# A change to a kernel

A Trainium2 kernel in Tile for eight cores. Each change is traced through the code before it is run; then its result is given, and at the end why.

## The inputs

From the reference program:

~~~python
D_MODEL = 1024
BATCH = 1
SEQ = 128
DEPTH = 2
DEC_BATCH = 1
DEC_SEQ = 512
PAST_LEN = 128
GRID_W = 64
MIX_WIDTH = D_MODEL
A_WIDTH = MIX_WIDTH // 2
A_HEADS = 4
A_DV = A_WIDTH // A_HEADS
A_DK = A_DV
QK = A_HEADS * A_DK
CONV_K = 3
DELTA_CHUNK = 64
B_WIDTH = MIX_WIDTH // 4
B_GROUPS = 4
B_GC = B_WIDTH // B_GROUPS
SGU_CHUNK = 128
C_WIDTH = MIX_WIDTH - A_WIDTH - B_WIDTH
POOL_WINDOWS = (2, 4, 8, 16)
C_GC = C_WIDTH // len(POOL_WINDOWS)
IN_SPLITS = (QK, QK, A_WIDTH, A_WIDTH, 2 * A_HEADS, 2 * A_HEADS, B_WIDTH, B_WIDTH, C_WIDTH)
IN_COLS = sum(IN_SPLITS)
FF_HIDDEN = ((8 * D_MODEL // 3 + 255) // 256) * 256
N_MOD = 6
EPS = 1e-6
kernel_name = 'hybrid_delta_sgu_pool_dit_step'
_first_inputs = setup_float32
_narrow_inputs = setup_float32
~~~

The reference program's inputs, by name, type and shape, before any split over the cores:

~~~text
x_prompt: bfloat16 [1, 128, 1024]
x_sample: bfloat16 [1, 512, 1024]
state_delta: bfloat16 [1, 2, 2, 4, 128, 128]
c: bfloat16 [1, 1024]
c_ctx: bfloat16 [1024]
w_in: bfloat16 [2, 1024, 2832]
conv_w: bfloat16 [2, 3, 1536]
a_log: bfloat16 [2, 2, 4]
dt_bias: bfloat16 [2, 2, 4]
delta_norm_g: bfloat16 [2, 128]
sgu_norm_g: bfloat16 [2, 256]
w_spatial: bfloat16 [2, 4, 128, 128]
b_spatial: bfloat16 [2, 4, 128]
w_pool: bfloat16 [2, 4, 64, 64]
pool_scale: bfloat16 [2, 256]
w_out: bfloat16 [2, 1024, 1024]
norm1_g: bfloat16 [2, 1024]
norm2_g: bfloat16 [2, 1024]
w_mod: bfloat16 [2, 1024, 6144]
b_mod: bfloat16 [2, 6144]
w_gu: bfloat16 [2, 1024, 5632]
w_down: bfloat16 [2, 2816, 1024]
norm_f: bfloat16 [1024]
~~~

## The kernel

This version passes the check below. Parts that the changes do not touch are left out, as marked.

~~~python
import numpy as np
import ml_dtypes
from concourse import mybir, bass
BF = mybir.dt.bfloat16
F32 = mybir.dt.float32
AF = mybir.ActivationFunctionType
ALU = mybir.AluOpType
AX = mybir.AxisListType
GRP = [list(range(8))]
EPS = 1e-6
NEG = -30000.0
QE = 0.128
NSLAB = 10
NMID = 6
NWARM = 8
def input_shard_spec():
    a8 = ("core_a", "core_b", "hbm")
    hd = ("core_a", "core_b")
    return {
        "x_prompt": (None, a8, None),
        "x_sample": (None, a8, None),
        "state_delta": (None, None, "hbm", hd, None, None),
        "w_down": (None, a8, None),
        "w_spatial": (None, hd, None, None),
        "b_spatial": (None, hd, None),
        "w_pool": (None, hd, None, "hbm"),
        "norm1_g": (None, a8),
        "norm2_g": (None, a8),
        "pool_scale": (None, a8),
        "sgu_norm_g": (None, a8),
        "a_log": (None, "hbm", hd),
        "dt_bias": (None, "hbm", hd),
    }
# ... lines 34 to 61 left out
def kernel(tc, ins, outs):
    nc = tc.nc
    V, A, G, T, SP = nc.vector, nc.scalar, nc.gpsimd, nc.tensor, nc.sync
# ... lines 65 to 77 left out
    with ExitStack() as es:
        P = es.enter_context(tc.sbuf_pool(name="persist", bufs=1))
        W2 = es.enter_context(tc.sbuf_pool(name="work", bufs=2))
        W1 = es.enter_context(tc.sbuf_pool(name="work1", bufs=1))
        WM = es.enter_context(tc.sbuf_pool(name="wmods", bufs=NSLAB))
        PB = es.enter_context(tc.psum_pool(name="pbig", bufs=2))
        PS = es.enter_context(tc.psum_pool(name="psm", bufs=4))
        def big(nm):
            return PB.tile([128, 1024], F32, name=nm, tag="big")
        def sm(nm):
            return PS.tile([128, 512], F32, name=nm, tag="sm")
        def pt(shape, dt, nm, tag=None):
            return P.tile(shape, dt, name=nm, tag=tag or nm)
        def regs(eng):
            p = eng.partition_id()
            return eng.snap(p), eng.snap(p // 2), eng.snap(p % 2)
# ... lines 94 to 100 left out
        I = Iw[:]
# ... lines 102 to 105 left out
        def nml(l):
            return cd[:, 384 + (l - 1) * 64:384 + l * 64]
# ... lines 108 to 114 left out
        wi = pt([128, 8, 688], BF, "wi", "wi")
# ... lines 116 to 120 left out
        chain_ = [None]
        def act(*a, **kw):
            return chained(lambda: A.activation(*a, **kw))
        def chained(f):
            if chain_[0] is None:
                i = f()
            else:
                with tc.issue_after(chain_[0]):
                    i = f()
            chain_[0] = i.ins
            return i
        def expset():
            chained(lambda: A.preload_act_table_set("natural_log_exp_and_others"))
        def siluset():
            chained(lambda: A.preload_act_table_set("silu_and_others"))
        SP.dma_start(out=stA[0:8, :], in_=ins["c"][0].rearrange("(a b) -> a b", b=128))
        SP.dma_start(out=stA[8:16, :], in_=ins["c_ctx"][:].rearrange("(a b) -> a b", b=128))
        A.dma_start(out=Iw[:], in_=id_d[:, :])
        A.dma_start(out=xl[0:64, :], in_=ins["x_sample"][0])
        A.dma_start(out=xl[64:80, :], in_=ins["x_prompt"][0])
        A.dma_start(out=pec[:], in_=col_d[:, :])
        def load_mod(l, j, gate=None):
            dst = WM.tile([128, 8, 128], BF, name="wmod", tag="wmod")
            if gate is not None:
                gate(dst[:, 0, 0:1])
            wv = ins["w_mod"][l].rearrange("(k p) (j n) -> j p k n", p=128, n=1024)
            SP.dma_start(out=dst[:], in_=wv[j][:, :, ds(pid * 128, 128)])
            return dst
        bmv = ins["b_mod"][:, :].rearrange("l (j b p) -> (l j) b p", b=8, p=128)
        SP.dma_start(out=stA[16:28, :], in_=bmv[:, ds(pid, 1), :].rearrange("a b p -> a (b p)"))
        G.dma_start(out=stA[28:30, :], in_=ins["norm1_g"][:, :])
        G.dma_start(out=stA[30:32, :], in_=ins["norm2_g"][:, :])
# ... lines 153 to 160 left out
        JJ = pt([128, 2, 128], BF, "JJ")
        G.dma_start(out=cd[:], in_=cdir_d[:, :])
        G.dma_start(out=adt[:, 0:2], in_=ins["a_log"][:, :, :].flatten().partition_broadcast(128))
        G.dma_start(out=adt[:, 2:4], in_=ins["dt_bias"][:, :, :].flatten().partition_broadcast(128))
        G.dma_start(out=stB[0:8, :], in_=ins["norm_f"][:].rearrange("(a b) -> a b", b=128))
        G.dma_start(out=stB[26:28, :], in_=ins["delta_norm_g"][:, :])
        G.dma_start(out=stB[28:30, 32:64], in_=ins["pool_scale"][:, :])
        G.dma_start(out=stB[28:30, 96:128], in_=ins["pool_scale"][:, :])
        G.dma_start(out=stB[30:32, :], in_=ins["b_spatial"][:, 0, :])
# ... lines 170 to 175 left out
        def wi_load(w, l, which):
            wv = ins["w_in"][l].rearrange("(k p) n -> p k n", p=128)
            cols = {
                "g": [(512, 16, 2048)],
                "q": [(0, 128, hh * 128)],
                "k": [(128, 128, 512 + hh * 128)],
                "v": [(256, 128, 1024 + hh * 128)],
                "z": [(384, 128, 1536 + hh * 128)],
                "t": [(528, 32, 2320 + pid * 32), (560, 32, 2320 + oth * 32), (592, 32, 2064 + pid * 32), (624, 64, 2576 + hh * 64)],
            }[which]
            for o, n, c in cols:
                SP.dma_start(out=w[:, :, o:o + n], in_=wv[:, :, c:c + n] if isinstance(c, int) else wv[:, :, ds(c, n)])
# ... lines 188 to 191 left out
        SP.dma_start(out=poolm[:], in_=pool_d[ds(hh, 1), :, :].rearrange("a p n -> (a p) n"))
        def xchg(o, i, **kw):
            xchgs([(o, i)], **kw)
        def xchgs(pairs, **kw):
            with tc.collective(replica_groups=GRP, shared_outs=[o for o, _ in pairs], sems=1) as cc:
                (recv,) = cc.sems
                inc = 0
                for o, i in pairs:
                    inc += cc.remote_dma_broadcast_einops(o, i, remote_sem=recv, **kw)
                cc.wait_inc(recv, inc, acquire=[o for o, _ in pairs])
        def xchgs_each(items):
            with tc.collective(replica_groups=GRP, shared_outs=[o for o, _, _ in items], sems=len(items)) as cc:
                incs = [cc.remote_dma_broadcast_einops(o, i, remote_sem=cc.sems[n], **kw) for n, (o, i, kw) in enumerate(items)]
                for n, (o, _, _) in enumerate(items):
                    cc.wait_inc(cc.sems[n], incs[n], acquire=[o])
        def pair(nm):
            return big(nm)
        def blk(ps, f):
            o = (f // 4) * 512 + (f % 4) * 80
            return ps[:, o:o + 80]
        def half(ps, h_):
            return ps[:, h_ * 512:h_ * 512 + 320].rearrange("p (f n) -> p f n", n=80)
        pst = sm("pst")
# ... lines 215 to 220 left out
        xf = pt([128, 8, 80], F32, "xf")
# ... lines 222 to 227 left out
        A.copy(xf[:, 4:8, 64:80], half(px, 1)[:, :, 64:80])
        def modmm(ps, o, w):
            for k in range(8):
                T.matmul(ps[:, o:o + 2], lhsT=w[:, k, :], rhs=cs[:, k, :], start=(k == 0), stop=(k == 7))
        pm = sm("pm0")
# ... lines 233 to 245 left out
        MA = pt([128, 8, 4], F32, "MA")
        xchg(MA[:], ma[:].rearrange("p a b -> p (a b)"), repeat="R p f -> S p R f")
        def full(src, nm, pool=None):
            t = (pool or W1).tile([128, 8, 80], F32, name=nm, tag=nm)
            G.tensor_copy(t[:, :, 0:64], src[:, :, 0:1].to_broadcast([128, 8, 64]))
            G.tensor_copy(t[:, :, 64:80], src[:, :, 1:2].to_broadcast([128, 8, 16]))
            return t
        def rstd(nm):
            sq = W1.tile([128, 8, 80], BF, name="sqx", tag="sqx")
            pss = sm("pss")
            for h_ in range(2):
                A.activation(sq[:, h_ * 4:h_ * 4 + 4, :], xf[:, h_ * 4:h_ * 4 + 4, :], AF.Square)
            for f in range(8):
                lastpe[0] = T.matmul(pss[:, 0:80], lhsT=ones[:], rhs=sq[:, f, :], start=(f == 0), stop=(f == 7)).ins
            r = W2.tile([128, 80], F32, name="r" + nm, tag="r")
            act(r[:], pss[:, 0:80], AF.Ln, bias=epc[:, 0:1], scale=1.0 / 1024)
            act(r[:], r[:], AF.Exp, scale=-0.5)
            return r
        def r8k(tl):
            return tl[:].rearrange("p k (r n) -> p k r n", r=8)
        def xs(XA_, k):
            return XA_[k // 4][0][:, k % 4, :]
        def xp(XA_, k):
            return XA_[k // 4][1][:, k % 4, :]
        def h_tiles():
            return [(W2.tile([128, 4, 64], BF, name=f"hs{i}", tag=f"hs{i}"), W2.tile([128, 4, 16], BF, name=f"hp{i}", tag=f"hp{i}")) for i in range(2)]
        def send(nm, hh_):
            XA = [(pt([128, 4, 512], BF, f"XS{i}{nm}", f"XS{i}"), pt([128, 4, 128], BF, f"XP{i}{nm}", f"XP{i}")) for i in range(2)]
            aps = [[t[:] for t in x] for x in XA]
            with tc.collective(replica_groups=GRP, shared_outs=aps[0] + aps[1], sems=2) as cc:
                incs = []
                for i in range(2):
                    incs.append(sum(cc.remote_dma_broadcast_einops(r8k(XA[i][j]), hh_[i][j][:], remote_sem=cc.sems[i], repeat="R p k f -> S p k R f") for j in range(2)))
                for i in range(2):
                    cc.wait_inc(cc.sems[i], incs[i], acquire=aps[i])
            warm(hh_[1][0])
            return XA
        def warm(dep):
            pwm = sm("pwm")
            with tc.issue_after(lastpe[0]):
                for _ in range(NWARM):
                    T.matmul(pwm[:], lhsT=dep[:].rearrange("p k n -> p (k n)")[:, 0:128], rhs=zer[:], start=True, stop=True)
        lastpe = [None]
        zer = pt([128, 512], BF, "zer")
        V.memset(zer[:], 0.0)
        def send_h(nm, afull, sfull):
            r = rstd(nm)
            xa = W1.tile([128, 8, 80], F32, name="xa", tag="xa")
            V.tensor_tensor(xa[:], xf[:], afull[:], ALU.mult)
            hh_ = h_tiles()
            for i in range(2):
                k_ = slice(i * 4, i * 4 + 4)
                V.tensor_tensor(xa[:, k_], xa[:, k_], r[:].unsqueeze(1).to_broadcast([128, 4, 80]), ALU.mult)
                V.tensor_tensor(hh_[i][0][:], xa[:, k_, 0:64], sfull[:, k_, 0:64], ALU.add)
                V.tensor_tensor(hh_[i][1][:], xa[:, k_, 64:80], sfull[:, k_, 64:80], ALU.add)
            return send(nm, hh_)
        def add_x(gf, srcs, base=None):
            tmp = W1.tile([128, 8, 80], F32, name="xtmp", tag="xtmp")
            for h_ in range(2):
                s_ = slice(h_ * 4, h_ * 4 + 4)
                V.tensor_tensor(tmp[:, s_, :], srcs[h_], gf[:, s_, :], ALU.mult)
                V.tensor_tensor(xf[:, s_, :], (base or xf)[:, s_, :], tmp[:, s_, :], ALU.add)
        def r8(ap):
            return ap.rearrange("p (r n) -> p r n", r=8)
        def proj(ps, w, c0, c1, XA_, ks=range(8)):
            n = c1 - c0
            for k in ks:
                T.matmul(ps[0:n, 0:512], lhsT=w[:, k, c0:c1], rhs=xs(XA_, k), start=(k == 0), stop=(k == 7))
                T.matmul(ps[0:n, 512:640], lhsT=w[:, k, c0:c1], rhs=xp(XA_, k), start=(k == 0), stop=(k == 7))
        Hn = [pt([128, 5, 128], BF, f"H{l}") for l in range(1, 7)]
        for l in range(6):
            V.memset(Hn[l][:], 0.0)
        epz = pt([128, 8, 2, 80], BF, "epz")
        ep1 = pt([128, 8, 80], BF, "ep1")
        ysd = pt([128, 5, 128], BF, "ysd")
        V.memset(ysd[:], 0.0)
        stp = pt([128, 2, 128], BF, "stp")
        r = rstd("a0")
        xr = W1.tile([128, 8, 80], F32, name="xa", tag="xa")
        V.tensor_tensor(xr[:], xf[:], r[:].unsqueeze(1).to_broadcast([128, 8, 80]), ALU.mult)
        hh_ = h_tiles()
        for i in range(2):
            k_ = slice(i * 4, i * 4 + 4)
            for s_, n0, n1 in ((0, 0, 64), (1, 64, 80)):
                n = n1 - n0
                E = V if s_ == 0 else G
                E.tensor_tensor(xr[:, k_, n0:n1], xr[:, k_, n0:n1], MA[:, k_, s_:s_ + 1].to_broadcast([128, 4, n]), ALU.mult)
                hlast = E.tensor_tensor(hh_[i][s_][:], xr[:, k_, n0:n1], MA[:, k_, 2 + s_:3 + s_].to_broadcast([128, 4, n]), ALU.add)
                if s_ == 0:
                    hs_last = hlast
        pst2 = sm("pst2")
# ... lines 337 to 353 left out
        def diags(l):
            with tc.issue_after(hs_last.ins):
                for c in (1, 0, 2):
                    for t in range(3):
                        V.tensor_scalar(dg[:, l * 9 + c * 3 + t, :], I, tap[:, c * 2 + l, t:t + 1], None, ALU.mult)
        def gate_w(l, w):
            g_ = pt([128, 8, 2], BF, f"gw{l}", "gw")
            v_ = w[:, :, 512:528].rearrange("p k (g i) -> p k g i", i=8)[:, :, :, ds(gi, 1)].rearrange("p k g i -> p k (g i)")
            for c, m in ((0, -1.0), (1, 1.0)):
                V.tensor_scalar(g_[:, :, c], v_[:, :, c], m, None, ALU.mult)
            return g_
        gw = gate_w(0, wi)
# ... lines 366 to 369 left out
        XA = send("a0", hh_)
        diags(0)
        gate = pt([128, 1], BF, "gate")
        G.tensor_copy(gate[:], XA[1][1][:, 0, 0:1])
        def after(dst):
            G.tensor_copy(dst, gate[0:dst.shape[0], :])
        for o in (256, 384, 528, 560, 592, 624):
# ... lines 377 to 380 left out
        G.dma_start(out=sng[:], in_=ins["sgu_norm_g"][:, :].flatten().partition_broadcast(128))
        G.dma_start(out=wsp[:], in_=ins["w_spatial"][:, 0].rearrange("l t s -> t l s"))
        G.dma_start(out=wpl[:], in_=ins["w_pool"][:, 0].rearrange("l c d -> c l d"))
        G.dma_start(out=s0[:], in_=ins["state_delta"][0, :, 0, 0].rearrange("l k e -> k l e"))
        def load_wo(l):
            wov = ins["w_out"][l]
            a_ = pt([128, 4, 1024], BF, f"woA{l}", "woA")
            b_ = pt([128, 4, 1024], BF, f"woB{l}", "woB")
            after(a_[:, 0, 0:1])
            after(b_[:, 0, 0:1])
            for d_ in range(2):
                for i_, r0 in enumerate((512, 768)):
                    o_ = d_ * 64 + i_ * 32
                    SP.dma_start(out=b_[o_:o_ + 32], in_=wov[r0:r0 + 256, :].rearrange("(h d p) n -> d p h n", d=2, p=32)[d_])
            SP.dma_start(out=a_[:], in_=wov[0:512, :].rearrange("(r p) n -> p r n", p=128))
            return a_, b_
        def load_gu(l):
            gv = ins["w_gu"][l].rearrange("(k p) n -> p k n", p=128)
            g_ = pt([128, 8, 704], BF, f"wg{l}", "wg")
            after(g_[:, 0, 0:1])
            after(g_[:, 0, 352:353])
            SP.dma_start(out=g_[:, :, 0:352], in_=gv[:, :, ds(pid * 352, 352)])
            SP.dma_start(out=g_[:, :, 352:704], in_=gv[:, :, ds(2816 + pid * 352, 352)])
            return g_
        def load_down(l):
            d_ = pt([128, 3, 1024], BF, f"wd{l}", "wd")
            after(d_[:, 0, 0:1])
            after(d_[0:96, 2, 0:1])
            SP.dma_start(out=d_[:, 0:2, :], in_=ins["w_down"][l][0:256, :].rearrange("(k p) n -> p k n", p=128))
            SP.dma_start(out=d_[0:96, 2, :], in_=ins["w_down"][l][256:352, :])
            return d_
        def late_consts():
            diags(1)
            sgh = pt([128, 64], F32, "sgh")
            V.tensor_scalar(sgh[:], sng[:], 0.5, None, ALU.mult)
            bsh = pt([128, 2], F32, "bsh")
            V.tensor_scalar(bsh[:], pv[:, 30:32], 0.5, None, ALU.mult)
            pws = sm("pws")
            for l in range(2):
                T.matmul(pws[:, l * 128:(l + 1) * 128], lhsT=wsp[:, l, :], rhs=I, start=True, stop=True)
            wsT = pt([128, 2, 128], BF, "wsT")
            V.tensor_copy(wsT[:], pws[:, 0:256].rearrange("p (l n) -> p l n", l=2))
            wp2 = pt([64, 2, 128], BF, "wp2")
            V.memset(wp2[:], 0.0)
            for d_ in range(2):
                V.tensor_scalar(wp2[:, :, d_ * 64 + 32:d_ * 64 + 64], wpl[:], dm[0:64, d_:d_ + 1], None, ALU.mult)
            return sgh, bsh, wsT, wp2
        LATE = [(0, j) for j in range(2, 6)] + [(1, j) for j in range(6)]
        slabs = [load_mod(l_, j, after) for l_, j in LATE[:4]]
        wo = load_wo(0)
        wgd = [load_gu(0), None]
        mhalf = pt([128, 5], F32, "mhalf")
        V.memset(mhalf[:], -0.5)
        GR = ((0, 3), (3, 5))
        a2a = dict(rearrange="R p S f -> S p R f")
        gather = dict(repeat="R p f -> S p R f")
        def mods(l, pm, o):
            modmm(pm, o * 2, slabs[l * 4 + o])
        def mods_out(l, pm):
            n, b0 = (4, 0) if l == 0 else (6, 4)
            m = pt([128, n, 2], F32, f"ml{l}")
            V.tensor_tensor(m[:], pm[:, 0:2 * n].rearrange("p (a s) -> p a s", s=2), mb_[:, b0:b0 + n].unsqueeze(2).to_broadcast([128, n, 2]), ALU.add)
            V.tensor_tensor(m[:], m[:], mg_[:, b0:b0 + n].unsqueeze(2).to_broadcast([128, n, 2]), ALU.mult)
            ML_ = pt([128, 8, 2 * n], F32, f"ML{l}")
            return ML_[:], m[:].rearrange("p a b -> p (a b)"), gather
        def mixer(l, w, gw, XA_):
            with tc.manual_schedule(engines={mybir.EngineType.PE, mybir.EngineType.Activation, mybir.EngineType.DVE}):
                return mixer_body(l, w, gw, XA_)
        def mixer_body(l, w, gw, XA_):
            sgh, bsh, wsT, wp2 = late
            def u5(ap):
                return ap.rearrange("p (u n) -> p u n", n=128)
            qts = {}
            def sel_a(c, ps, parts=(0, 1)):
                if c not in qts:
                    qts[c] = W2.tile([128, 640], BF, name="qt", tag="qt")
                for i in parts:
                    o, n = ((0, 512), (512, 128))[i]
                    A.activation(qts[c][:, o:o + n], ps[:, o:o + n], AF.Identity, scale=dm[:, 0:1])
            def sel_v(c, ps, parts=(0, 1)):
                for i in parts:
                    if i == 0:
                        V.scalar_tensor_tensor(qf[c][:, 1:513], ps[:, 511::-1], dm[:, 1:2], qts[c][:, 0:512], ALU.mult, ALU.add)
                    else:
                        V.scalar_tensor_tensor(qf[c][:, 515:643], ps[:, 639:511:-1], dm[:, 1:2], qts[c][:, 512:640], ALU.mult, ALU.add)
            def conv_feat(c, pc, tps=range(3)):
                for tp_ in tps:
                    D = dg[:, l * 9 + c * 3 + tp_, :]
                    T.matmul(pc[:, 0:512], lhsT=D, rhs=qf[c][:, tp_:tp_ + 512], start=(tp_ == 0), stop=(tp_ == 2))
                    T.matmul(pc[:, 512:640], lhsT=D, rhs=qf[c][:, 514 + tp_:514 + tp_ + 128], start=(tp_ == 0), stop=(tp_ == 2))
            def conv_tok(c, pc, t):
                o = t * 128 if t < 4 else 514
                for tp_ in range(3):
                    T.matmul(pc[:, t * 128:(t + 1) * 128], lhsT=qf[c][:, o + tp_:o + tp_ + 128], rhs=dg[:, l * 9 + c * 3 + tp_, :],
                             start=(tp_ == 0), stop=(tp_ == 2))
            def pj(ps, c, k0, k1):
                proj(ps, w, c * 128, c * 128 + 128, XA_, range(k0, k1))
            def lhx(t, k):
                return xs(XA_, k)[:, t * 128:(t + 1) * 128] if t < 4 else xp(XA_, k)
            tm = pt([128, 5, 160], F32, "tm")
            xz = pt([128, 8, 320], BF, "xz", "dp0")
            for i in range(2):
                V.tensor_copy(xz[:, i * 4:i * 4 + 4, 0:256], XA_[i][0][:, :, ds(vhf * 256, 256)])
                V.tensor_copy(xz[:, i * 4:i * 4 + 4, 256:320], XA_[i][1][:, :, ds(vhf * 64, 64)])
            psk = big("psk")
            pj(psk, 1, 0, 8)
# ... lines 487 to 490 left out
            for t in range(5):
                for k in range(8):
                    T.matmul(pgt[:, t * 2:t * 2 + 2], lhsT=lhx(t, k), rhs=gw[:, k, :], start=(k == 0), stop=(k == 7))
            gt = W2.tile([128, 2, 5], F32, name="gt", tag="gt")
            V.tensor_tensor(gt[:], pgt[:, 0:10].rearrange("p (t g) -> p g t", g=2), dtb[:, l, :].unsqueeze(2).to_broadcast([128, 2, 5]), ALU.add)
            ab = W2.tile([128, 2, 5], F32, name="ab", tag="ab")
            V.scalar_tensor_tensor(ab[:], gt[:], -1.0, gt[:], ALU.mult, ALU.max)
            sel_v(1, psk, (1,))
            act(ab[:], ab[:], AF.Exp, scale=-1.0)
            act(ab[:], ab[:], AF.Ln, bias=1.0)
            siluset()
            psq = big("psq")
# ... lines 503 to 505 left out
            hl_ = W2.tile([128, 2, 2, 5], BF, name="hl", tag="hl")
# ... lines 507 to 521 left out
            ghl = W2.tile([128, 2, 5], BF, name="ghl", tag="ghl")
            V.tensor_copy(ghl[:], gf4[:, :, 1, :])
            lb = W2.tile([128, 2, 5], F32, name="lb", tag="lb")
# ... lines 525 to 532 left out
            gcs = W2.tile([128, 2, 5], F32, name="gcs", tag="gcs")
            V.tensor_copy(gcs[:], pgc[:, 0:10].rearrange("p (a t) -> p a t", t=5))
            ex = W2.tile([128, 3, 5], F32, name="ex", tag="ex")
            V.tensor_tensor(ex[:, 1, :], gcs[:, 1], gcs[:, 0], ALU.subtract)
            sqk = W1.tile([128, 640], BF, name="sqk", tag="sqk")
            V.tensor_tensor(sqk[:], kc[:], kc[:], ALU.mult)
            qraw = W1.tile([128, 640], BF, name="qraw", tag="qraw")
            V.tensor_copy(qraw[:], psq[:, 0:640])
            pEs = [sm("pEA"), sm("pEB")]
            def cu(ps, u):
                g = 0 if u < 3 else 1
                o = (u - GR[g][0]) * 128
                return ps[g][:, o:o + 128]
            def decay_mm(g):
                u0, u1 = GR[g]
                T.matmul(u5(pEs[g][:, 0:(u1 - u0) * 128]), lhsT=I, rhs=mneg.unsqueeze(1).to_broadcast([128, u1 - u0, 128]), start=True, stop=False)
                for u in range(u0, u1):
                    for hl in range(2):
                        T.matmul(cu(pEs, u), lhsT=ghl[:, hl, u:u + 1].to_broadcast([128, 128]), rhs=tri, start=False, stop=(hl == 1 and u == u1 - 1))
# ... lines 552 to 559 left out
            lnn = W2.tile([128, 5], F32, name="lnn", tag="lnn")
            lcj = W2.tile([128, 2, 5], F32, name="lcj", tag="lcj")
# ... lines 562 to 583 left out
            rn0 = W2.tile([128, 5], F32, name="rn0", tag="rn0")
# ... lines 585 to 588 left out
            X = pt([128, 5, 128], BF, "X")
            U = pt([128, 5, 128], BF, "U")
            TT = pt([128, 5, 128], BF, "TT")
# ... lines 592 to 610 left out
            for o, n, f0, f1 in ((1, 512, 511, None), (515, 128, 639, 511)):
                q0 = W1.tile([128, n], BF, name=f"q0{n}", tag=f"q0{n}")
                G.tensor_scalar(q0[:], qraw[:, o - 1 if n == 512 else 512:640 if n == 128 else 512], dm[:, 0:1], None, ALU.mult)
                q1 = W1.tile([128, n], BF, name=f"q1{n}", tag=f"q1{n}")
# ... lines 615 to 617 left out
            g1 = W1.tile([128, 5, 96], F32, name="g1", tag="g1")
            th = W1.tile([128, 5, 96], F32, name="th", tag="th")
            s2 = W1.tile([128, 5, 64], F32, name="s2", tag="s2")
            gl = pt([128, 5, 96], F32, "gl")
            vn = W1.tile([128, 5, 32], BF, name="vn", tag="vn")
# ... lines 623 to 625 left out
            def tk(t):
                o = t * 160 if t < 3 else 512 + (t - 3) * 160
                return res["ptk"][:, o:o + 160]
            def tok(t, k0, k1):
                if t == 0 and k0 == 0:
                    res["ptk"] = big("ptk")
                for k in range(k0, k1):
                    T.matmul(tk(t), lhsT=lhx(t, k), rhs=w[:, k, 528:688], start=(k == 0), stop=(k == 7))
            def tok_out(t0, t1):
                o = t0 * 160 if t0 < 3 else 512 + (t0 - 3) * 160
                A.copy(tm[:, t0:t1, :], res["ptk"][:, o:o + (t1 - t0) * 160].rearrange("p (t c) -> p t c", c=160))
            def v_conv(t):
                if t == 0:
                    res["pcv"] = big("pcv")
                conv_tok(2, res["pcv"], t)
            def v_silu():
                act(vtm0[:], u5(res["pcv"][:, 0:640]), AF.Silu)
                G.tensor_tensor(vtm[:], vtm0[:], rn0[:].unsqueeze(2).to_broadcast([128, 5, 128]), ALU.mult)
            def selv(i):
                o, n = ((0, 256), (256, 256), (512, 128))[i]
                if i < 2:
                    V.scalar_tensor_tensor(qf[2][:, 1 + o:1 + o + n], psv[:, 511 - o:(511 - o - n if o == 0 else None):-1], dm[:, 1:2], qts[2][:, o:o + n], ALU.mult, ALU.add)
                else:
                    sel_v(2, psv, (1,))
            def gelu_sq(t0, t1):
                A.activation(g1[:, t0:t1], tm[:, t0:t1, 0:96], AF.Square, scale=0.044715 ** 0.5)
            def gelu_arg(t0, t1):
                V.scalar_tensor_tensor(g1[:, t0:t1], g1[:, t0:t1], 1.0, tm[:, t0:t1, 0:96], ALU.add, ALU.mult)
            def gelu_tanh(t0, t1):
                act(th[:, t0:t1], g1[:, t0:t1], AF.Tanh, scale=0.7978845608028654)
            def gelu_out(t0, t1):
                V.scalar_tensor_tensor(gl[:, t0:t1], th[:, t0:t1], 1.0, tm[:, t0:t1, 0:96], ALU.add, ALU.mult)
            def gelu_s2(t0, t1):
                A.activation(s2[:, t0:t1], gl[:, t0:t1, 0:64], AF.Square)
            gls = W1.tile([128, 5, 32], F32, name="gls", tag="gls")
            glm = W1.tile([128, 5, 2, 32], F32, name="glm", tag="glm")
            def sgu_norm():
                rv = W2.tile([128, 5], F32, name="rv", tag="rv")
                V.tensor_reduce(rv[:], s2[:], axis=AX.X, op=ALU.add)
                V.tensor_scalar(rv[:], rv[:], 1.0 / 64, 4 * EPS, ALU.mult, ALU.add)
                G.tensor_tensor(gls[:], gl[:, :, 0:32], sgh[:, l * 32:(l + 1) * 32].unsqueeze(1).to_broadcast([128, 5, 32]), ALU.mult)
                G.tensor_tensor(rv[:], rv[:], mhalf[:], ALU.pow)
                G.tensor_tensor(vn[:], gls[:], rv[:].unsqueeze(2).to_broadcast([128, 5, 32]), ALU.mult)
                G.tensor_tensor(glm[:], gl[:, :, 64:96].unsqueeze(2).to_broadcast([128, 5, 2, 32]), dm[:].unsqueeze(1).unsqueeze(3).to_broadcast([128, 5, 2, 32]), ALU.mult)
            def z_mm(k0, k1):
                if k0 == 0:
                    res["psz"] = big("psz")
                for k in range(k0, k1):
                    T.matmul(res["psz"][:, 0:320], lhsT=w[:, k, 384:512], rhs=xz[:, k, :], start=(k == 0), stop=(k == 7))
            def z_out():
                for lo, n, o in ((0, 64, 0), (64, 16, 256)):
                    act(epz[:, :, 0, lo:lo + n].rearrange("p (a r) n -> p a r n", a=2),
                        res["psz"][:, o:o + 4 * n].rearrange("p (r n) -> p r n", r=4).unsqueeze(1).to_broadcast([128, 2, 4, n]), AF.Silu)
            def pool_in():
                ppb = W1.tile([128, 5, 64], BF, name="ppb", tag="ppb")
                G.tensor_copy(ppb[:], tm[:, :, 96:160])
                res["ppb"] = ppb
            def cross_mm():
                res["pA"] = sm("pA")
                for t in range(3):
                    T.matmul(res["pA"][:, t * 128:(t + 1) * 128], lhsT=kc[:, (t + 1) * 128:(t + 2) * 128], rhs=kc[:, t * 128:(t + 1) * 128], start=True, stop=True)
            def cross_out():
                for t in range(3):
                    A.activation(Am[:, t, :], res["pA"][:, t * 128:(t + 1) * 128], AF.Identity, scale=ex[:, 0, t + 1:t + 2])
            L = lambda f, *a: (lambda: f(*a))
# ... lines 691 to 697 left out
            def run(d, lv):
                for f in d[lv]:
                    f()
            def hcs(tl, b, sel, u0, u1):
                return tl[:, u0:u1].rearrange("p u (g two b) -> p u g two b", two=2, b=b)[:, :, :, sel, :]
            def hc1(tl, u, b, sel):
                return tl[:, u, :].rearrange("p (g two b) -> p g two b", two=2, b=b)[:, :, sel, :]
            for lv in range(1, 7):
                b = 1 << lv
                ng = 64 // b
                h_ = Hn[lv - 1]
                def pvw(ps, g, o):
                    u0, u1 = GR[g]
                    return ps[:, o:o + (u1 - u0) * 64].rearrange("p (u g b) -> p u g b", u=u1 - u0, b=b)
                def pv1(ps, g, o, u):
                    o += (u - GR[g][0]) * 64
                    return ps[:, o:o + 64].rearrange("p (g b) -> p g b", b=b)
# ... lines 715 to 739 left out
            def acc(o, lhsT, rhs):
                return T.matmul(o, lhsT=lhsT, rhs=rhs, start=False, stop=True, skip_group_check=True)
            nx1 = W2.tile([128, 5], F32, name="nx1", tag="nx1")
            G.tensor_scalar(nx1[:], ex[:, 1, :], -1.0, None, ALU.mult)
            S = s0[:, l, :]
# ... lines 745 to 749 left out
            def wta(t):
                V.tensor_scalar(wTa[:, t, :], pw[:, t * 128:(t + 1) * 128], ex[:, 2, t - 1:t], -1.0, ALU.mult, ALU.mult)
# ... lines 752 to 755 left out
            pd = W1.tile([64, 640], BF, name="pd", tag="pd")
            A.copy(pd[:], ppl[0:64, 0:640])
            pzt = sm("pzt")
            def pz(i):
                return pzt[:, i * 128:(i + 1) * 128]
# ... lines 761 to 772 left out
            def vstep(i):
                vt = pt([128, 128], BF, f"vt{i}")
                V.tensor_copy(vt[:], pz(i))
                vts.append(vt)
            def gstep(i):
                acc(pz(i + 1), Gm[:, i, :], vts[i][:])
                pS = sm("pS")
                T.matmul(pS[:, 0:128], lhsT=kd[:, i, :], rhs=vts[i][:], start=True, stop=True)
                return pS
            def state(i, pS):
                Sn = pt([128, 128], BF, f"S{i}")
                V.scalar_tensor_tensor(Sn[:], Ss[i], ex[:, 2, i:i + 1], pS[:, 0:128], ALU.mult, ALU.add)
                Ss.append(Sn[:])
# ... lines 786 to 805 left out
            vtp = W2.tile([128, 128], BF, name="vtp", tag="vtp")
# ... lines 807 to 830 left out
            def o_mm(i):
                T.matmul(oreg[i], lhsT=Ss[i], rhs=qd[:, i * 128:(i + 1) * 128], start=True, stop=False)
                T.matmul(oreg[i], lhsT=vts[i][:], rhs=qkd[:, i, :], start=False, stop=True)
            op = pt([128, 8, 80], BF, "op")
            opv = op[:, :, 0:64].rearrange("p (u r) n -> p u r n", r=2)
            otp = W1.tile([128, 128], BF, name="otp", tag="otp")
            otA = W1.tile([128, 256], BF, name="otA", tag="otA")
            otB = W1.tile([128, 256], BF, name="otB", tag="otB")
            def flip(ps, nat, u_lo, u_hi):
                rev = ps[:, 255::-1]
                for j, u in enumerate((u_lo, u_hi)):
                    V.scalar_tensor_tensor(opv[:, u], rev[:, j * 128:(j + 1) * 128].rearrange("p (r n) -> p r n", r=2), dm[:, 1:2],
                                           nat[:, j * 128:(j + 1) * 128].rearrange("p (r n) -> p r n", r=2), ALU.mult, ALU.add)
# ... lines 844 to 864 left out
            for t in range(5):
                acc(pY[:, t * 128:(t + 1) * 128], ysd[:, t, :], I)
            A.activation(ep1[:, :, 0:64], r8(pY[:, 0:512]), AF.Identity, scale=pv[:, 28 + l:29 + l])
            A.activation(ep1[:, :, 64:80], r8(pY[:, 512:640]), AF.Identity, scale=pv[:, 28 + l:29 + l])
            A.copy(stp[:, l, :], pSp[:, 128:256])
            expset()
            if l == 0:
                pm = sm("pm1")
                for o in range(4):
                    mods(0, pm, o)
                mitem = mods_out(0, pm)
            EZ = pt([128, 8, 160], BF, "EZ")
            E1 = pt([128, 8, 80], BF, "E1")
            OA = pt([128, 8, 80], BF, "OA")
            items = [(EZ[:], epz[:].rearrange("p s a n -> p s (a n)"), a2a), (OA[:], op[:], a2a), (E1[:], ep1[:], a2a)]
            if l == 0:
                items.append(mitem)
            else:
                sta = pt([128, 8, 256], BF, "sta", "dp0")
                items.append((sta[:], stp[:].rearrange("p l e -> p (l e)"), gather))
            xchgs_each(items)
            pwm = sm("pwm")
            for _ in range(NMID):
                T.matmul(pwm[:], lhsT=I, rhs=zer[:], start=True, stop=True)
            if l == 0:
                MLs[0] = mitem[0]
                G.tensor_copy(gate[:], E1[:, 0, 0:1])
                slabs.extend(load_mod(l_, j, after) for l_, j in LATE[4:])
                wgd[1] = load_down(0)
            gcol = full(MLs[0][:, :, 0:2] if l == 0 else MLs[1][:, :, 4:6], "gf", W2)
            if l == 1:
                for l_ in range(2):
                    for d_ in range(2):
                        SP.dma_start(out=outs[2][0, l_, d_].rearrange("h k e -> k h e"),
                                     in_=sta[:].rearrange("p (h d) f -> p h d f", d=2)[:, :, d_, l_ * 128:(l_ + 1) * 128])
            ezv = EZ[:].rearrange("p (h d) n -> p h d n", d=2)
            e1v = E1[:].rearrange("p (h d) n -> p h d n", d=2)
            oav = OA[:].rearrange("p (h d) n -> p h d n", d=2)
            po = sm("po")
            os_ = W1.tile([128, 4, 80], BF, name="os", tag="os")
            V.tensor_tensor(os_[:], oav[:, :, 0, :], oav[:, :, 1, :], ALU.add)
            so = W1.tile([128, 4, 80], BF, name="so", tag="so")
            A.activation(so[:], os_[:], AF.Square, scale=1.0 / QE)
            T.matmul(po[:, 0:320].rearrange("p (h n) -> p h n", h=4), lhsT=ones[:], rhs=ezv[:, :, 0, 80:160], start=True, stop=False, skip_group_check=True)
            T.matmul(po[:, 0:320], lhsT=ones[:], rhs=so[:].rearrange("p h n -> p (h n)"), start=False, stop=True, skip_group_check=True)
            ro = W1.tile([128, 4, 80], F32, name="ro", tag="ro")
            act(ro[:], po[:, 0:320].rearrange("p (h n) -> p h n", h=4), AF.Ln, bias=epo[:, 0:1], scale=QE * QE / 128)
            act(ro[:], ro[:], AF.Exp, scale=-0.5)
            og = W1.tile([128, 4, 80], F32, name="og", tag="og")
            V.tensor_tensor(og[:].unsqueeze(2), os_[:].unsqueeze(2), ezv[:, :, ds(vq, 1), 0:80], ALU.mult)
            eb = W1.tile([128, 4, 80], BF, name="eb", tag="eb")
            V.tensor_tensor(eb[:], e1v[:, :, 0], e1v[:, :, 1], ALU.add)
            yh = W1.tile([128, 4, 80], BF, name="yh", tag="yh")
            V.scalar_tensor_tensor(yh[:], og[:], pv[:, 26 + l:27 + l], ro[:], ALU.mult, ALU.mult)
            pmx = pair("pmx")
            for f in range(8):
                for h_ in range(4):
                    T.matmul(blk(pmx, f), lhsT=wo[1][:, h_, f * 128:(f + 1) * 128], rhs=eb[:, h_, :], start=(f % 4 == 0 and h_ == 0), stop=True, skip_group_check=True)
            for f in range(8):
                for h_ in range(4):
                    acc(blk(pmx, f), wo[0][:, h_, f * 128:(f + 1) * 128], yh[:, h_, :])
            add_x(gcol, [half(pmx, 0), half(pmx, 1)])
        def ffn(XA_, wgd_, gc):
            g_, d_ = wgd_
            acts = []
            for j, (c0, n) in enumerate(((0, 128), (128, 128), (256, 96))):
                pg = big("pg")
                pu = big("pu")
                if j == 0:
                    for ks in (range(4), range(4, 8)):
                        proj(pg, g_, c0, c0 + n, XA_, ks)
                        proj(pu, g_, 352 + c0, 352 + c0 + n, XA_, ks)
                else:
                    proj(pg, g_, c0, c0 + n, XA_)
                    proj(pu, g_, 352 + c0, 352 + c0 + n, XA_)
                sg = W2.tile([128, 640], BF, name="sg", tag="sg")
                act(sg[0:n, :], pg[0:n, 0:640], AF.Silu)
                ac = pt([128, 640], BF, f"ac{j}")
                V.tensor_tensor(ac[0:n, :], pu[0:n, 0:640], sg[0:n, :], ALU.mult)
                acts.append((ac, n))
            expset()
            drs = []
            for h_ in range(2):
                dp = pt([128, 8, 320], BF, f"dp{h_}")
                for q_ in range(4):
                    f = h_ * 4 + q_
                    pdn = big("pdn")
                    for k, (ac, n) in enumerate(acts):
                        T.matmul(pdn[:, 0:512], lhsT=d_[0:n, k, f * 128:(f + 1) * 128], rhs=ac[0:n, 0:512], start=(k == 0), stop=(k == 2))
                        T.matmul(pdn[:, 512:640], lhsT=d_[0:n, k, f * 128:(f + 1) * 128], rhs=ac[0:n, 512:640], start=(k == 0), stop=(k == 2))
                    o0 = q_ * 80
                    if q_ % 2 == 0:
                        A.activation(dp[:, :, o0:o0 + 64], r8(pdn[:, 0:512]), AF.Identity, scale=gc[:, f, 0:1])
                        V.tensor_scalar(dp[:, :, o0 + 64:o0 + 80], r8(pdn[:, 512:640]), gc[:, f, 1:2], None, ALU.mult)
                    else:
                        V.tensor_scalar(dp[:, :, o0:o0 + 64], r8(pdn[:, 0:512]), gc[:, f, 0:1], None, ALU.mult)
                        A.activation(dp[:, :, o0 + 64:o0 + 80], r8(pdn[:, 512:640]), AF.Identity, scale=gc[:, f, 1:2])
                dr = pt([128, 8, 320], BF, f"dr{h_}", f"XS{h_}")
                xchg(dr[:], dp[:], rearrange="R p S f -> S p R f")
                drs.append(dr)
            psu = pair("psu")
            for h_ in range(2):
                for R_ in range(8):
                    T.matmul(psu[:, h_ * 512:h_ * 512 + 320], lhsT=I, rhs=drs[h_][:, R_, :], start=(R_ == 0), stop=(R_ == 7))
            for h_ in range(2):
                s_ = slice(h_ * 4, h_ * 4 + 4)
                V.tensor_tensor(xf[:, s_, :], xf[:, s_, :], half(psu, h_), ALU.add)
        MLs = [None, None]
        late = None
        for l in range(2):
            if l == 0:
                late = late_consts()
            mixer(l, wi if l == 0 else wi1, gw, XA)
            M, o = MLs[l], 2 if l == 0 else 6
            af = full(M[:, :, o + 2:o + 4], "af")
            sf = full(M[:, :, o:o + 2], "sf")
            XA = send_h(f"b{l}", af, sf)
            if l == 0:
                G.tensor_copy(gate[:], XA[1][1][:, 0, 0:1])
                wi1 = pt([128, 8, 688], BF, "wi1", "wi")
                for c in (0, 128, 256, 384, 512, 528, 560, 592, 624):
                    after(wi1[:, 0, c:c + 1])
                for c in "gkqvtz":
                    wi_load(wi1, 1, c)
                gw = gate_w(1, wi1)
                wo = load_wo(1)
            if l == 0:
                pm = sm("pm2")
                for o_ in range(6):
                    mods(1, pm, o_)
                mitem = mods_out(1, pm)
                xchgs_each([mitem])
                MLs[1] = mitem[0]
            ffn(XA, wgd, M[:, :, o + 4:o + 6])
            if l == 0:
                af = full(MLs[1][:, :, 2:4], "af")
                sf = full(MLs[1][:, :, 0:2], "sf")
                XA = send_h("a1", af, sf)
                G.tensor_copy(gate[:], XA[1][1][:, 0, 0:1])
                wgd = [load_gu(1), load_down(1)]
        xa = W1.tile([128, 8, 80], BF, name="xb", tag="xb")
        for h_ in range(2):
            k_ = slice(h_ * 4, h_ * 4 + 4)
            V.tensor_tensor(xa[:, k_], xf[:, k_], pv[:, h_ * 4:h_ * 4 + 4].unsqueeze(2).to_broadcast([128, 4, 80]), ALU.mult)
        sq = W1.tile([128, 8, 80], BF, name="sqx", tag="sqx")
        for h_ in range(2):
            A.activation(sq[:, h_ * 4:h_ * 4 + 4, :], xf[:, h_ * 4:h_ * 4 + 4, :], AF.Square)
        pss = sm("pssf")
        for f in range(8):
            T.matmul(pss[0:80, 0:1], lhsT=sq[:, f, :], rhs=ones[:, 0:1], start=(f == 0), stop=(f == 7))
        rt = W2.tile([80, 1], F32, name="rt", tag="rt")
        act(rt[:], pss[0:80, 0:1], AF.Ln, bias=epc[0:80, 0:1], scale=1.0 / 1024)
        act(rt[:], rt[:], AF.Exp, scale=-0.5)
        yts, YAs = [], []
        pxt = big("pxt")
        for h_ in range(2):
            for q_ in range(4):
                T.matmul(pxt[0:80, h_ * 512 + q_ * 128:h_ * 512 + (q_ + 1) * 128], lhsT=xa[:, h_ * 4 + q_, :], rhs=I, start=True, stop=True)
            yt = W2.tile([80, 512], BF, name="yt", tag="yt")
            if h_ == 0:
# ... lines 1025 to 1030 left out
        for h_ in range(2):
# ... lines 1032 to 1034 left out
~~~

## The check

Each version is built for the chip and then run in the instruction-level simulator with its race detector on. The run must end, and the outputs must be finite and agree with the reference within bounds. A version can fail by a data race, a semaphore race, a deadlock, NaN or inf, wrong values, a read of memory that it has not written, or a refusal by the build. The simulator fills memory that was never written with NaN and refuses most reads of bytes that still belong to an earlier tile. Tile gives a tile its slot at its first write; tiles of one tag take their slots in the order in which the code first writes them, while other ready work may be reordered; a deadlock over slots is found when the kernel is built.

## Change 1, to the kernel above

~~~diff
--- before.py
+++ after.py
@@ -10,7 +10,8 @@
 EPS = 1e-6
 NEG = -30000.0
 QE = 0.128
-NSLAB = 10
+FT = ((0, 128), (128, 128), (256, 96))
+NSLAB = 6
 NMID = 6
 NWARM = 8
 def input_shard_spec():
@@ -299,12 +300,35 @@
                 V.tensor_tensor(hh_[i][0][:], xa[:, k_, 0:64], sfull[:, k_, 0:64], ALU.add)
                 V.tensor_tensor(hh_[i][1][:], xa[:, k_, 64:80], sfull[:, k_, 64:80], ALU.add)
             return send(nm, hh_)
-        def add_x(gf, srcs, base=None):
+        def add_x(gf, srcs, then):
             tmp = W1.tile([128, 8, 80], F32, name="xtmp", tag="xtmp")
             for h_ in range(2):
                 s_ = slice(h_ * 4, h_ * 4 + 4)
                 V.tensor_tensor(tmp[:, s_, :], srcs[h_], gf[:, s_, :], ALU.mult)
-                V.tensor_tensor(xf[:, s_, :], (base or xf)[:, s_, :], tmp[:, s_, :], ALU.add)
+                V.tensor_tensor(xf[:, s_, :], xf[:, s_, :], tmp[:, s_, :], ALU.add)
+                then(h_, s_)
+        def bias_cols(sh, g_):
+            shb = W1.tile([128, 8, 2], BF, name="shb", tag="shb")
+            V.tensor_copy(shb[:], sh)
+            pb = sm("pb")
+            for j, (c0, n) in enumerate(FT):
+                for gu in range(2):
+                    o_ = (j * 2 + gu) * 2
+                    for k in range(8):
+                        lastpe[0] = T.matmul(pb[0:n, o_:o_ + 2], lhsT=g_[:, k, gu * 352 + c0:gu * 352 + c0 + n], rhs=shb[:, k, :], start=(k == 0), stop=(k == 7)).ins
+            bc = pt([128, 12], F32, "bc")
+            V.tensor_copy(bc[:, 0:8], pb[:, 0:8])
+            V.tensor_copy(bc[0:96, 8:12], pb[0:96, 8:12])
+            return bc
+        def send_raw(nm, hb, sh, g_):
+            r = rstd(nm)
+            bc = bias_cols(sh, g_)
+            XB = [pt([128, 4, 8, 80], BF, f"XB{i}{nm}", f"XS{i}") for i in range(2)]
+            RA = pt([128, 8, 80], F32, "RA")
+            warm(hb[1])
+            xchgs_each([(XB[i][:].rearrange("p k r n -> p k r n"), hb[i][:], dict(repeat="R p k f -> S p k R f")) for i in range(2)]
+                       + [(RA[:], r[:], dict(repeat="R p f -> S p R f"))])
+            return XB, RA, bc
         def r8(ap):
             return ap.rearrange("p (r n) -> p r n", r=8)
         def proj(ps, w, c0, c1, XA_, ks=range(8)):
@@ -315,7 +339,6 @@
         Hn = [pt([128, 5, 128], BF, f"H{l}") for l in range(1, 7)]
         for l in range(6):
             V.memset(Hn[l][:], 0.0)
-        epz = pt([128, 8, 2, 80], BF, "epz")
         ep1 = pt([128, 8, 80], BF, "ep1")
         ysd = pt([128, 5, 128], BF, "ysd")
         V.memset(ysd[:], 0.0)
@@ -478,7 +501,8 @@
             def lhx(t, k):
                 return xs(XA_, k)[:, t * 128:(t + 1) * 128] if t < 4 else xp(XA_, k)
             tm = pt([128, 5, 160], F32, "tm")
-            xz = pt([128, 8, 320], BF, "xz", "dp0")
+            epz = pt([128, 8, 2, 80], BF, "epz")
+            xz = pt([128, 8, 320], BF, "xz")
             for i in range(2):
                 V.tensor_copy(xz[:, i * 4:i * 4 + 4, 0:256], XA_[i][0][:, :, ds(vhf * 256, 256)])
                 V.tensor_copy(xz[:, i * 4:i * 4 + 4, 256:320], XA_[i][1][:, :, ds(vhf * 64, 64)])
@@ -880,7 +904,7 @@
             if l == 0:
                 items.append(mitem)
             else:
-                sta = pt([128, 8, 256], BF, "sta", "dp0")
+                sta = pt([128, 8, 256], BF, "sta", "xz")
                 items.append((sta[:], stp[:].rearrange("p l e -> p (l e)"), gather))
             xchgs_each(items)
             pwm = sm("pwm")
@@ -889,9 +913,10 @@
             if l == 0:
                 MLs[0] = mitem[0]
                 G.tensor_copy(gate[:], E1[:, 0, 0:1])
-                slabs.extend(load_mod(l_, j, after) for l_, j in LATE[4:])
-                wgd[1] = load_down(0)
-            gcol = full(MLs[0][:, :, 0:2] if l == 0 else MLs[1][:, :, 4:6], "gf", W2)
+                slabs.extend(load_mod(l_, j, after) for l_, j in LATE[4:8])
+            gcol = full(MLs[0][:, :, 0:2] if l == 0 else MLs[1][:, :, 4:6], "gf")
+            o = 4 if l == 0 else 8
+            af = full(MLs[l][:, :, o:o + 2], "af")
             if l == 1:
                 for l_ in range(2):
                     for d_ in range(2):
@@ -923,84 +948,100 @@
             for f in range(8):
                 for h_ in range(4):
                     acc(blk(pmx, f), wo[0][:, h_, f * 128:(f + 1) * 128], yh[:, h_, :])
-            add_x(gcol, [half(pmx, 0), half(pmx, 1)])
-        def ffn(XA_, wgd_, gc):
+            hb = [W2.tile([128, 4, 80], BF, name=f"hb{i}", tag=f"hs{i}") for i in range(2)]
+            add_x(gcol, [half(pmx, 0), half(pmx, 1)], lambda h_, s_: V.tensor_tensor(hb[h_][:], xf[:, s_, :], af[:, s_, :], ALU.mult))
+            return hb
+        def ffn(XB, RA, bc, wgd_, gc, mid):
             g_, d_ = wgd_
+            rv = RA[:].rearrange("p r n -> p (r n)")
             acts = []
-            for j, (c0, n) in enumerate(((0, 128), (128, 128), (256, 96))):
+            def pr(ps, c0, n, ks=range(8)):
+                for k in ks:
+                    x = XB[k // 4][:, k % 4].rearrange("p r n -> p (r n)")
+                    T.matmul(ps[0:n, 0:512], lhsT=g_[:, k, c0:c0 + n], rhs=x[:, 0:512], start=(k == 0), stop=(k == 7))
+                    T.matmul(ps[0:n, 512:640], lhsT=g_[:, k, c0:c0 + n], rhs=x[:, 512:640], start=(k == 0), stop=(k == 7))
+            for j, (c0, n) in enumerate(FT):
                 pg = big("pg")
                 pu = big("pu")
-                if j == 0:
-                    for ks in (range(4), range(4, 8)):
-                        proj(pg, g_, c0, c0 + n, XA_, ks)
-                        proj(pu, g_, 352 + c0, 352 + c0 + n, XA_, ks)
-                else:
-                    proj(pg, g_, c0, c0 + n, XA_)
-                    proj(pu, g_, 352 + c0, 352 + c0 + n, XA_)
+                for ks in (range(4), range(4, 8)) if j == 0 else (range(8),):
+                    pr(pg, c0, n, ks)
+                    pr(pu, 352 + c0, n, ks)
+                if j == 1:
+                    mid()
+                tg = W1.tile([128, 640], F32, name="tg", tag="xtmp")
+                V.tensor_tensor(tg[0:n, :], pg[0:n, 0:640], rv[0:n], ALU.mult)
                 sg = W2.tile([128, 640], BF, name="sg", tag="sg")
-                act(sg[0:n, :], pg[0:n, 0:640], AF.Silu)
+                sb = W1.tile([128, 640], BF, name="sb", tag="sqk")
+                sr = W1.tile([128, 640], BF, name="sr", tag="qraw")
+                for s_, lo, hi in ((0, 0, 64), (1, 64, 80)):
+                    act(r8(sg[0:n, :])[:, :, lo:hi], r8(tg[0:n, :])[:, :, lo:hi], AF.Silu, bias=bc[0:n, j * 4 + s_:j * 4 + s_ + 1])
+                    G.tensor_scalar(r8(sb[0:n, :])[:, :, lo:hi], r8(sg[0:n, :])[:, :, lo:hi], bc[0:n, j * 4 + 2 + s_:j * 4 + 3 + s_], None, ALU.mult)
+                V.tensor_tensor(sr[0:n, :], sg[0:n, :], rv[0:n], ALU.mult)
                 ac = pt([128, 640], BF, f"ac{j}")
-                V.tensor_tensor(ac[0:n, :], pu[0:n, 0:640], sg[0:n, :], ALU.mult)
+                V.tensor_tensor(sr[0:n, :], pu[0:n, 0:640], sr[0:n, :], ALU.mult)
+                V.tensor_tensor(ac[0:n, :], sr[0:n, :], sb[0:n, :], ALU.add)
                 acts.append((ac, n))
             expset()
             drs = []
             for h_ in range(2):
-                dp = pt([128, 8, 320], BF, f"dp{h_}")
+                dps = [pt([128, 8, 2, 80], BF, f"dp{h_}{e_}", (None, "epz", "xz", "tm")[h_ * 2 + e_]) for e_ in range(2)]
                 for q_ in range(4):
                     f = h_ * 4 + q_
                     pdn = big("pdn")
                     for k, (ac, n) in enumerate(acts):
                         T.matmul(pdn[:, 0:512], lhsT=d_[0:n, k, f * 128:(f + 1) * 128], rhs=ac[0:n, 0:512], start=(k == 0), stop=(k == 2))
                         T.matmul(pdn[:, 512:640], lhsT=d_[0:n, k, f * 128:(f + 1) * 128], rhs=ac[0:n, 512:640], start=(k == 0), stop=(k == 2))
-                    o0 = q_ * 80
-                    if q_ % 2 == 0:
-                        A.activation(dp[:, :, o0:o0 + 64], r8(pdn[:, 0:512]), AF.Identity, scale=gc[:, f, 0:1])
-                        V.tensor_scalar(dp[:, :, o0 + 64:o0 + 80], r8(pdn[:, 512:640]), gc[:, f, 1:2], None, ALU.mult)
-                    else:
-                        V.tensor_scalar(dp[:, :, o0:o0 + 64], r8(pdn[:, 0:512]), gc[:, f, 0:1], None, ALU.mult)
-                        A.activation(dp[:, :, o0 + 64:o0 + 80], r8(pdn[:, 512:640]), AF.Identity, scale=gc[:, f, 1:2])
-                dr = pt([128, 8, 320], BF, f"dr{h_}", f"XS{h_}")
-                xchg(dr[:], dp[:], rearrange="R p S f -> S p R f")
-                drs.append(dr)
+                    for s_, lo, hi in ((0, 0, 64), (1, 64, 80)):
+                        src, dst = r8(pdn[:, 0:640])[:, :, lo:hi], dps[q_ % 2][:, :, q_ // 2, lo:hi]
+                        if q_ % 2 == 0:
+                            A.activation(dst, src, AF.Identity, scale=gc[:, f, s_:s_ + 1])
+                        else:
+                            V.tensor_scalar(dst, src, gc[:, f, s_:s_ + 1], None, ALU.mult)
+                for e_ in range(2):
+                    dr = pt([128, 8, 160], BF, f"dr{h_}{e_}", "EZ" if h_ == e_ == 0 else None)
+                    drs.append((dr[:], dps[e_][:].rearrange("p r q n -> p r (q n)"), a2a))
+            xchgs_each(drs)
             psu = pair("psu")
-            for h_ in range(2):
+            for i, (dr, _, _) in enumerate(drs):
+                h_, e_ = divmod(i, 2)
+                ps = psu[:, h_ * 512 + e_ * 160:h_ * 512 + e_ * 160 + 160]
                 for R_ in range(8):
-                    T.matmul(psu[:, h_ * 512:h_ * 512 + 320], lhsT=I, rhs=drs[h_][:, R_, :], start=(R_ == 0), stop=(R_ == 7))
-            for h_ in range(2):
-                s_ = slice(h_ * 4, h_ * 4 + 4)
-                V.tensor_tensor(xf[:, s_, :], xf[:, s_, :], half(psu, h_), ALU.add)
+                    T.matmul(ps, lhsT=I, rhs=dr[:, R_, :], start=(R_ == 0), stop=(R_ == 7))
+                x = xf[:, h_ * 4 + e_:h_ * 4 + 4:2, :]
+                V.tensor_tensor(x, x, ps.rearrange("p (q n) -> p q n", q=2), ALU.add)
         MLs = [None, None]
         late = None
         for l in range(2):
             if l == 0:
                 late = late_consts()
-            mixer(l, wi if l == 0 else wi1, gw, XA)
+            hb = mixer(l, wi if l == 0 else wi1, gw, XA)
             M, o = MLs[l], 2 if l == 0 else 6
-            af = full(M[:, :, o + 2:o + 4], "af")
-            sf = full(M[:, :, o:o + 2], "sf")
-            XA = send_h(f"b{l}", af, sf)
+            XB, RA, bc = send_raw(f"b{l}", hb, M[:, :, o:o + 2], wgd[0])
             if l == 0:
-                G.tensor_copy(gate[:], XA[1][1][:, 0, 0:1])
+                G.tensor_copy(gate[:], RA[:, 0, 0:1])
+                slabs.extend(load_mod(l_, j, after) for l_, j in LATE[8:])
+                wgd[1] = load_down(0)
                 wi1 = pt([128, 8, 688], BF, "wi1", "wi")
                 for c in (0, 128, 256, 384, 512, 528, 560, 592, 624):
                     after(wi1[:, 0, c:c + 1])
                 for c in "gkqvtz":
                     wi_load(wi1, 1, c)
+            def mid():
+                if l == 0:
+                    pm = sm("pm2")
+                    for o_ in range(6):
+                        mods(1, pm, o_)
+                    mitem = mods_out(1, pm)
+                    xchgs_each([mitem])
+                    MLs[1] = mitem[0]
+            ffn(XB, RA, bc, wgd, M[:, :, o + 4:o + 6], mid)
+            if l == 0:
                 gw = gate_w(1, wi1)
-                wo = load_wo(1)
-            if l == 0:
-                pm = sm("pm2")
-                for o_ in range(6):
-                    mods(1, pm, o_)
-                mitem = mods_out(1, pm)
-                xchgs_each([mitem])
-                MLs[1] = mitem[0]
-            ffn(XA, wgd, M[:, :, o + 4:o + 6])
-            if l == 0:
                 af = full(MLs[1][:, :, 2:4], "af")
                 sf = full(MLs[1][:, :, 0:2], "sf")
                 XA = send_h("a1", af, sf)
                 G.tensor_copy(gate[:], XA[1][1][:, 0, 0:1])
+                wo = load_wo(1)
                 wgd = [load_gu(1), load_down(1)]
         xa = W1.tile([128, 8, 80], BF, name="xb", tag="xb")
         for h_ in range(2):
~~~

### Trace

1. The diff in order.
 - `NSLAB` 10→6 (tag `wmod`); `FT` added.
 - `add_x` gains `then`.
 - New `bias_cols` (tags `shb`, `sm`, `bc`) and `send_raw` (tags `XS0/1`, `RA`, `r`).
 - `epz` moves into `mixer_body`; `xz` gets its own tag, shared by `sta`.
 - `LATE[4:]` is split into `[4:8]` and `[8:]`; `load_down(0)` moves after `send_raw`.
 - `gf` moves to W1; `af` is built in the mixer; `hb` uses tags `hs0/1`.
 - `ffn` is rewritten: tags `xtmp`, `sqk`, `qraw`, tiles `dp**`, `dr**`, with `mid`.
 - The loop order changes for `gate_w` and `load_wo`.

2. Slabs: do six slots suffice? `LATE` has 10 entries. The lines that load the first two are left out; slabs (0,0) and (0,1) are taken as already consumed for `MA`. `LATE[:4]` makes six tiles. `mods(0, pm, o)` reads slabs 0..3, then `load_mod` for `[4:8]` takes four slots and `[8:]` two more. Each reused slot belongs to an initial slab or to slabs 0..3, all read by matmuls earlier in the code. `mods(1, pm, o_)` reads `slabs[4 + o_]`, 4..9, and `[8:]` is appended before `ffn` calls `mid`. No slot waits on a later reader, so this closes.

3. Mod column indices. ML0 holds gate, shift, scale, gate for j=2..5: columns 0:2, 2:4, 4:6, 6:8. The mixer's `af` uses o=4 for l=0, formerly `o + 2` with o=2. For l=1 it uses 8:10, formerly 6+2. `sh` is `M[:, :, o:o + 2]`, the old `sf`; `gc` is unchanged. `MLs[0]` is set before `full`, and `MLs[1]` is set by `mid` in layer 0. These match.

4. `bias_cols`. j=0 writes columns 0..3, j=1 4..7, j=2 8..11 on 96 partitions. Each group of eight matmuls ends before the next `start=True`. Could that start harm finished columns of the bank? The Trainium skill's PSUM page says the first matmul clears written-bits, not data; finished sums are only read afterwards. `bc[:, 0:8]` reads 128 written rows; `bc[0:96, 8:12]` reads 96. The gate bias `j * 4 + s_` equals (j*2+0)*2+s; the up bias `j * 4 + 2 + s_` equals (j*2+1)*2+s. Correct.

5. `send_raw`. `hb[i]` is [128,4,80], written by `then` for both halves. `XB` is [128,4,8,80], matching "R p k f -> S p k R f". `r` is [128,80] F32 and `RA` [128,8,80], the pattern already used for `MA`. Three items get three semaphores, each waited with its own count, so no wait can be met by another item's increments. `XB` takes the slot of `XS`, whose readers (projection, `xz` copies) are all in the earlier mixer; the order is XS, XB, XS, XB. `warm(hb[1])` flattens 320 columns and takes 128, all written.

6. Algebra. The old h = xf·r·af + sf. Now the projection of xf·af is scaled by `rv`, and W·sf is `bc`. `rv` must be the same on every partition: `pss` uses `ones[:]` as a full stationary operand, so each output partition holds the same sum. Then sg = Silu(pg·r + bg), `sb` = sg·bu, `sr` = pu·(sg·r), and `ac` = sg·(pu·r + bu). Correct, with two extra bf16 roundings.

7. Token layout. The columns of `x` are r*80+n, cut at 512 and 640, one bank each. Tokens are independent, so r=6 (480..559) crossing 512 is harmless for matmuls. `r8(pdn[:, 0:640])` reads over two banks in one instruction; the Trainium skill's advanced-details page allows several PSUM banks in one instruction. All reads of one `pdn` are on one engine, chosen by `q_ % 2`.

8. Operands. `tg` and the `pu` product each have one PSUM input. GpSimd's `tensor_scalar` reads only `sg` and `bc` in SBUF. `sg[0:n]` is covered by lo:hi 0:64 and 64:80 before `sr` reads it. `sb`, `sr` and `tg` reuse single slots per j; each is read before the next j's first write, so one slot cycles.

9. The down exchange. f = h*4+q goes to `dps[q % 2][:, :, q // 2]`. For h=1, q=3: dp11, index 1. After the exchange `dr11` holds features 5 and 7; `xf[:, 5:8:2]` names 5 and 7. For h=0, e=0: `xf[:, 0:4:2]` names 0 and 2. `ps` is 160 columns = 2×80.

10. `psu`: e=0 occupies 0..159 and e=1 160..319 of one bank. Can VectorE read e=0 while TensorE writes e=1? Both are accesses to one tile; Tile orders same-bank accesses of two engines within a tensor. The second start clears bits while e=0 is complete, so its data stays. No collision follows.

11. Tag reuse. epz: epz, dp01, epz, dp01. xz: xz, dp10, xz, sta, dp10, where `sta` is read by the output DMAs. tm: tm, dp11 (2560 of 3200 bytes). EZ: EZ, dr00, EZ, dr00. Every earlier tile's readers precede the next first write in the code. The lines that fill `epz[:, :, 1, :]` are left out; a complete fill in every mixer cannot be confirmed from the page, though no printed line initialises it outside.

12. `mid` runs with j=1's `pg` and `pu` live. It takes one `sm` slot, released by `mods_out` on VectorE, and no `big` slot. j=2's `pg` needs only `tg`'s read. No cycle appears. The slab loads of `LATE[8:]` depend on `RA`, which arrives before any projection output is used.

13. Reordered loads. `gate_w(1, wi1)` follows the `wi1` loads and precedes the mixer that takes `gw`. `load_wo(1)` rebinds `wo` before mixer 1. `wgd[1]` is set before `ffn` unpacks the list.

14. Space in bytes per partition: XS +2048; dp/xz tags 10240 to 7680; three new `dr` 7680; RA 2560; bc and shb about 80; hs tags +512; wmod −8192; gf −2560. The sum is 2048 − 2560 + 7680 + 2560 + 80 + 512 − 8192 − 2560 = −432. Not larger than before beyond small padding.

15. Weighing. No printed line leads to a fault. The riskiest new access is the `psu` read beside the next group's write, closed by same-bank ordering within one tile; next is the reuse of `EZ`, `epz` and `tm`, closed by readers preceding first writes. The unseen `epz` fill is the residual doubt. The forecast is a pass.

Verdict before the run: it passes the check (chance of passing: 80 in 100).

### Result

The version passed the check.

## Why change 1 passed

A near version deadlocked:

~~~text
concourse.bass_interp.DeadlockException: Deadlock detected!
Tile dp01_1524 (needed by I-1541, InstTensorScalarPtr from kernel.py::999) is waiting for a slot of tag 'epz' of pool 'persist' (bufs=1); all of that tag's slots are held by epz_242.
Tile pdn_1565 (needed by I-1566, InstMatmult from kernel.py::992) is waiting for a slot of tag 'big' of pool 'pbig' (bufs=2); all of that tag's slots are held by pdn_1534, pdn_1552.
Tile af_2382 (needed by I-2383, InstTensorCopy from kernel.py::251) is waiting for a slot of tag 'af' (without tag= or offset=, a tile's tag is its name) of pool 'work1' (bufs=1); all of that tag's slots are held by af_1653.
[cut]
~~~

From that version to this one:

~~~diff
--- before.py
+++ after.py
@@ -340,5 +340,4 @@
         for l in range(6):
             V.memset(Hn[l][:], 0.0)
-        epz = pt([128, 8, 2, 80], BF, "epz")
         ep1 = pt([128, 8, 80], BF, "ep1")
         ysd = pt([128, 5, 128], BF, "ysd")
@@ -503,4 +502,5 @@
                 return xs(XA_, k)[:, t * 128:(t + 1) * 128] if t < 4 else xp(XA_, k)
             tm = pt([128, 5, 160], F32, "tm")
+            epz = pt([128, 8, 2, 80], BF, "epz")
             xz = pt([128, 8, 320], BF, "xz")
             for i in range(2):
~~~

`dp01` takes the tag `epz` of the `persist` pool, which has `bufs=1`, so it can be written only once the `epz` tile holding that slot has been released. A release depends on every accessor of the tile.

In the near version one `epz` was created beside `ep1`, outside the layer loop. Its accessors included `z_out` and the exchange of layer 1's mixer. Layer 1 follows layer 0's `ffn`, which has to write `dp01` to finish. So layer 0's `dp01` waited for layer 1's use of `epz`, and layer 1 waited for `dp01`. The message names the pair: `dp01_1524` waits for tag `epz`, "held by epz_242". The `pdn` line is likely downstream: with `dp01` unwritable, `pdn` tiles stay unread and fill both `big` slots. The `af` wait is likely downstream too.

The passing version has `epz = pt([128, 8, 2, 80], BF, "epz")` inside `mixer_body`, so each layer makes its own tile. The order on the slot is epz, dp01, epz, dp01, and layer 0's tile has its last reader in `xchgs_each(items)`, before `ffn`. Tile finds this cycle while building, so the near version gave no program.

On a chip. No chip run of this version is shown, and a pass in the simulator leaves that open.

The trace in hindsight. Step 11 decided it with "epz: epz, dp01, epz, dp01", though the last step ranked the `psu` read as riskier and no step said what a shared tile would do.
Step 14, "XS +2048", is false: the old `dr` of 8*320*2 = 5120 bytes already sat in the `XS` tags and `XB` is also 5120, so growth is 0 and the sum is -2480, not "−432".
Step 6, "two extra bf16 roundings", is false: `shb`, `sb` and both writes of `sr` make four.
Steps 2 and 11 rested on left-out lines, the initial slabs and the fill of `epz[:, :, 1, :]`; the pass settles both for the checker.

To carry over. When a tile made once outside a layer loop starts sharing a one-slot tag with a tile written inside the loop, check whether a later layer still uses the first tile. If so, and that use depends on the tile written inside the loop, its slot is not released in time: give each layer its own tile or the two tiles separate tags, for example.
